# A change to a kernel

A Trainium2 kernel in raw Bass. Each change is traced through the code before it is run; then its result is given, and at the end why.

## The inputs

From the reference program:

~~~python
D_MODEL = 2048
BATCH = 1
SEQ = 256
DEPTH = 1
N_ATT_HEADS = 8
HEAD_DIM = 128
ATT_WIDTH = N_ATT_HEADS * HEAD_DIM
DILATED_PATTERNS = ((128, 1), (512, 4), (2048, 16))
ATT_BLOCK = 128
N_SGU_GROUPS = 8
SGU_WIDTH = 1024
SGU_GROUP_DIM = SGU_WIDTH // N_SGU_GROUPS
SGU_CHUNK = 128
N_BRANCHES = 2
BRANCH_WIDTH = 1024
IN_COLS = 3 * ATT_WIDTH + 2 * SGU_WIDTH + N_BRANCHES * D_MODEL
N_REL_BUCKETS = 32
REL_MAX_DISTANCE = 2048
N_EXPERTS = 16
N_EXPERT_GROUPS = 4
EXPERTS_PER_GROUP = N_EXPERTS // N_EXPERT_GROUPS
TOP_K = 2
D_EXPERT = 1024
DEEPNORM_ALPHA = (2 * DEPTH) ** 0.25
DEEPNORM_BETA = (8 * DEPTH) ** -0.25
LN_EPS = 1e-5
N_MOD = 6
kernel_name = "hybrid_dilated_sgu_grouped_moe_deepnorm"
_drawn_inputs = setup_inputs
def setup_inputs(seed: int = 0) -> dict:
    key = jax.random.key(seed)
    ks = jax.random.split(key, 24)
    nrm = lambda k, shape, s: jax.random.normal(k, shape, jnp.float32) * s
    D, L = D_MODEL, DEPTH
    return {
        'x': nrm(ks[0], (BATCH, SEQ, D), 1.0),
        'c': nrm(ks[1], (BATCH, D), 1.0),
        'rel_bias': nrm(ks[2], (N_REL_BUCKETS, N_ATT_HEADS), 0.5),
        'router_w': nrm(ks[3], (D, N_EXPERTS), D ** -0.5),
        'router_b': nrm(ks[4], (N_EXPERTS,), 0.01),
        'ada_w': nrm(ks[5], (L, D, N_MOD * D), D ** -0.5),
        'ada_b': nrm(ks[6], (L, N_MOD * D), 0.02),
        'w_in': nrm(ks[7], (L, D, IN_COLS), D ** -0.5),
        'sgu_ln_g': 1.0 + nrm(ks[8], (L, SGU_WIDTH), 0.02),
        'sgu_ln_b': nrm(ks[9], (L, SGU_WIDTH), 0.02),
        'sgu_w': nrm(ks[10], (L, N_SGU_GROUPS, SGU_CHUNK, SGU_CHUNK), SGU_CHUNK ** -0.5),
        'sgu_b': 1.0 + nrm(ks[11], (L, N_SGU_GROUPS, SGU_CHUNK), 0.02),
        'w_branch': nrm(ks[12], (L, N_BRANCHES, BRANCH_WIDTH, D), BRANCH_WIDTH ** -0.5),
        'w_out': nrm(ks[13], (L, D, D), DEEPNORM_BETA * D ** -0.5),
        'ln1_g': 1.0 + nrm(ks[14], (L, D), 0.02),
        'ln1_b': nrm(ks[15], (L, D), 0.02),
        'ln2_g': 1.0 + nrm(ks[16], (L, D), 0.02),
        'ln2_b': nrm(ks[17], (L, D), 0.02),
        'exp_w_gate': nrm(ks[18], (L, N_EXPERTS, D, D_EXPERT), D ** -0.5),
        'exp_w_up': nrm(ks[19], (L, N_EXPERTS, D, D_EXPERT), D ** -0.5),
        'exp_w_down': nrm(ks[20], (L, N_EXPERTS, D_EXPERT, D), DEEPNORM_BETA * D_EXPERT ** -0.5),
    }
def setup_inputs(seed=0):
    import zlib
    import numpy as np
    out = dict(_drawn_inputs(seed))
    spreads = {}
    factors = {'router_b': 8.0,
     'sgu_ln_g': 3.626,
     'sgu_ln_b': 8.0,
     'sgu_b': 3.578,
     'ln2_g': 2.903,
     'ln2_b': 2.827}
    for name, (base, spread) in spreads.items():
        noise = np.random.default_rng([zlib.crc32(name.encode()), seed]).standard_normal(out[name].shape)
        drawn = base * np.exp(spread * noise) if base else spread * noise
        out[name] = __import__('jax').numpy.asarray(drawn.astype(out[name].dtype))
    for name, factor in factors.items():
        out[name] = (out[name] * factor).astype(out[name].dtype)
    return out
~~~

## The kernel

This version passes the check below. Parts that the changes do not touch are left out, as marked.

~~~python
from contextlib import ExitStack
import concourse.bass as bass
from concourse import mybir
F32 = mybir.dt.float32
I32 = mybir.dt.int32
ALU = mybir.AluOpType
ACT = mybir.ActivationFunctionType
AX_X = mybir.AxisListType.X
P = 128
D = 2048
T = 256
TT = T // P
# ... lines 13 to 16 left out
NE = 16
# ... lines 18 to 24 left out
UW = 512
RING = 3
SLOT = KC * UW
CAP = 64
EXTRA = {1: (64, 32, 2), 2: (96, 32, 3), 3: (128, 64, 4), 4: (192, 64, 7)}
WIDE, NARROW = 0, 5
# ... lines 31 to 33 left out
GRP = 4
# ... lines 35 to 39 left out
IN_COL = {"q": 0, "k": 1024, "v": 2048, "u": 3072, "z": 4096, "gate0": 5120, "gate1": 7168}
# ... lines 41 to 64 left out
E_UNITS = 6
def seven(i):
    kind, j = W_UNITS[i]
    return kind in ("z", "v", "gate0", "gate1", "branch") or (kind == "out" and j < 3)
JOBS = [(i, m) for i in range(NW) if not seven(i) for m in range(2)]
JOB = {im: n for n, im in enumerate(JOBS)}
# ... lines 71 to 140 left out
def expert_at(g, le):
    router_group = (le + (2 if g < NE // GRP - 1 else 0)) % GRP
    return router_group * GRP + g
def strips(x):
    return P // (EXTRA[x][1] if x in EXTRA else CAP if x == WIDE else NARROW_SLOTS)
def rounds(x):
    return 4 // strips(x)
def pe_count(x, event):
    a = 2 * rounds(x) + 1
    return {"oneT": a, "h0": a + 1, "t0": a + 2, "h1": a + 3, "t1": a + 4, "y0": a + 5, "s0": a + 6, "y1": a + 7,
            "all": a + 8}[event]
# ... lines 152 to 157 left out
SUM_BANKS = (6, 7, 2, 3)
# ... lines 159 to 162 left out
AHEAD = E_PLACES
LOOP_SLOT = 100
# ... lines 165 to 171 stand in the diff
    return len(range(i, TURN_HALVES, E_PLACES))
BANK_JOBS = 2 + 2 * GRP
ADD_JOB = (0, 1, 3, 4, 5, 6, 8, 9)
GATHER_JOB = (7, 2)
def add_job(g, of, q, last):
    return g * BANK_JOBS + 1 + ADD_JOB[2 * of + q] - (last and of == GRP - 1)
def gather_job(g, pair):
    return g * BANK_JOBS + 1 + GATHER_JOB[pair] - (0 if pair else BANK_JOBS) if pair or g else 0
def program(nc, x_tok_d, x_T_d, c_T_d, rel_bias_d, router_w_d, router_b_d, ada_w_d, ada_b_d, ada_bT_d, w_in_d,
            sgu_g_d, sgu_b_d, sgu_wT_d, sgu_bias_d, w_branch_d, w_out_d, ln1_g_d, ln1_b_d, ln2_g_d, ln2_b_d,
            w_up_gate_d, w_down_d, square_d, slots_d, buckets_d, out_d):
    with ExitStack() as ctx:
        def sb(name, cols, dt=F32, parts=P):
            return ctx.enter_context(nc.sbuf_tensor(name, [parts, cols], dt))
        def sem(name):
            return ctx.enter_context(nc.semaphore(name))
# ... lines 188 to 195 left out
        region_g = sb("region_g", SLOT // 2)
        g1b = region_g[:, 0:D]
        g2n = sb("g2n", UW)
# ... lines 199 to 204 left out
        ones = sb("ones", P)
        eps = sb("eps", 1)
# ... lines 207 to 211 left out
        small = sb("small", 640)
# ... lines 213 to 215 left out
        psum = [ctx.enter_context(nc.psum_tensor(f"bank{i}", [P, 512], F32)) for i in range(8)]
        def slot(n):
            return ring[:, (n % RING) * SLOT:(n % RING + 1) * SLOT]
        ident = square[:, 0:P]
# ... lines 220 to 222 left out
        acc = region_a[:, :].rearrange("p (a d) -> p a d", a=TT)
# ... lines 224 to 234 left out
        sgu_g = region_x[:, 2048:3072]
        sgu_b = region_x[:, 3072:4096]
# ... lines 237 to 243 stand in the diff
        hotw = region_e[:, 512:768].rearrange("p (a n) -> p a n", a=TT)
        hotx = region_e[:, 768:896].rearrange("p (a s) -> p a s", a=TT)
# ... lines 246 to 248 left out
        hidT = [region_f[:, a:a + 8 * n].rearrange("p (k s) -> p k s", s=n)
                for a, n in ((0, 64), (512, 32), (768, 32), (1024, 64), (1536, 64), (0, 32))]
        ysb = [sgu_wT[:, 0:512], sgu_wT[:, 512:1024]]
        row_scale = [work[:, 0:P], work[:, P:2 * P]]
# ... lines 253 to 263 left out
        att_sums, u_sums = ({"S3": y[:, 0:4, P:T], **{
            name: t[:, c:c + 512].rearrange("p (k t) -> p k t", t=P) for name, t, c in places}}
            for y, places in ((attT, (("S1", region_e, 0), ("S2", region_e, 512), ("S4", region_e, 1024))),
# ... lines 267 to 272 stand in the diff
        back0 = [back[0], ada_rows[:, 0:T].rearrange("p (a t) -> p a t", a=TT)]
        pT = region_g[:, 2048:2048 + 2 * 3 * P]
        pTs = [pT[:, 0:3 * P], pT[:, 3 * P:]]
        ada_row = [ada_rows[:, 0:UW], ada_rows[:, UW:]]
        att_o = small[:, 0:16]
# ... lines 278 to 280 left out
        exp_table = att_o[:, 10:11]
# ... lines 282 to 284 left out
        lstat = small[:, 160:160 + TT * 24].rearrange("p (a n s) -> p a n s", a=TT, s=6)
        lmv = small[:, 208:212].rearrange("p (a s) -> p a s", s=2)
# ... lines 287 to 292 left out
        mask = small[:, 328:360]
        rank = small[:, 360:392]
        sel = small[:, 392:424]
        best = small[:, 424:456]
        gsc = small[:, 456:464]
# ... lines 298 to 303 stand in the diff
        toe_dram = nc.dram_tensor("toe_dram", (H, P, TOE), F32, kind="Internal")
# ... lines 305 to 309 left out
        extras_added = sem("extra_tiles_added")
# ... lines 311 to 325 left out
        s_sgubc = sem("sgu_norm_loaded")
# ... lines 327 to 333 stand in the diff
        s_ones = sem("ones_set")
# ... lines 335 to 384 left out
        l_var = sem("ln_var_ready")
# ... lines 386 to 401 left out
        t_taken = sem("turned_taken")
        m_full = [sem(f"bank{b}_full") for b in SUM_BANKS]
        m_taken = [sem(f"bank{b}_taken") for b in SUM_BANKS]
# ... lines 405 to 408 left out
        y_ready = sem("y_ready")
# ... lines 410 to 417 stand in the diff
        block = ctx.enter_context(nc.Block())
        def row_parts(n):
            odd = n in ODD_ROWS
            v_part = region_b[:, :] if odd else slot(n)[:, 0:8 * UW]
            z_part = region_d[:, :] if odd else slot(n)[:, 8 * UW:12 * UW]
            return v_part.rearrange("p (u kn) -> p u kn", u=2), z_part.rearrange("p (u kn) -> p u kn", u=1)
        def half_loaded(eng, n, h):
            if n in ODD_ROWS:
                eng.wait_ge(odd_rows[h], 16 * (ODD_ROWS.index(n) + 1))
# ... lines 427 to 444 left out
        def expert_half(g, t, h):
            if (g, 2 * t + h) == (0, AHEAD):
                return region_a[:, :]
            i = place_of(t, h)
            if i == E_PLACES - 1:
                return region_g[:, :]
            return slot(NFRONT + i // 2)[:, i % 2 * (SLOT // 2):(i % 2 + 1) * (SLOT // 2)]
# ... lines 452 to 469 left out
        def _(sp):
# ... lines 471 to 532 left out
            for n, (kind, i) in list(enumerate(STREAM))[RING + 2:]:
                if kind != "rows":
                    unit_used(sp, n - RING)
                if kind == "rows":
                    for part, (dst, kind, width) in enumerate(zip(row_parts(n), ("q", "k"), (2, 1))):
# ... lines 538 to 540 left out
                        first = IN_COL[kind] // UW
# ... lines 542 to 550 left out
            def load_half(g, t, h):
# ... lines 552 to 555 left out
                sp.dma_start(expert_half(g, t, h), src).then_inc(landed, 16)
            def half_multiplied(g, t, h):
                ne, s = g * GRP + t // E_UNITS, t % E_UNITS
                if (s, h) in ((1, 1), (3, 1)):
                    sp.wait_ge(h_full, ne * 2 + (s + 1) // 2)
                elif h == 1 and s >= 4:
                    sp.wait_ge(y_full, ne * 2 + s - 3)
                else:
                    sp.wait_ge(half_used, ne * HALVES + HALF_NO[s, h] + 1)
                sp.sem_inc(slot_freed, 1)
# ... lines 566 to 571 left out
            sp.wait_ge(lg_full, TT)
# ... lines 573 to 583 left out
            for i in range(E_PLACES, TURN_HALVES):
                half_multiplied(NE // GRP - 1, (i - E_PLACES) // 2, (i - E_PLACES) % 2)
# ... lines 586 to 601 stand in the diff
            pool.memset(ones[:, :], 1.0).then_inc(s_ones, 1)
            pool.memset(cond_pad[:, :], 0.0).then_inc(s_pad, 1)
# ... lines 604 to 621 left out
            for s in range(len(SUBS)):
                pool.wait_ge(prod_full, made(s, "M1"))
# ... lines 624 to 685 left out
        def more_tokens(eng, name, engine, count, here, body):
            for most, kind, xs in reversed(CLASSES):
                more = nc.body(f"{name}_{kind}", parent=here, valid_engines=[engine])
# ... lines 689 to 692 left out
        def bank_of(x, n):
            return psum[EXTRA[x][2]] if x in EXTRA else psum[n]
        def gather_pair(pe, g, pair):
            pe.wait_ge(hot_ready, g + 1)
            for b in range(len(SUM_BANKS)):
                pe.wait_ge(m_taken[b], gather_job(g, pair) + 1)
# ... lines 699 to 704 left out
                last.then_inc(m_full[b], 1)
# ... lines 706 to 711 left out
        def expert_pe(pe, mm, g, le, xs, part=WHOLE):
            ne = g * GRP + le
            base = NARROW if xs is None else WIDE
# ... lines 715 to 718 left out
            def gate_up(x, j, half, ks=range(8)):
# ... lines 720 to 722 left out
                for k in ks:
                    w = parts[k // 4]
                    for c in range(strips(x)):
                        last = nc.tensor.matmul(bank_of(x, j)[n * c:n * c + n, 0:2 * m], tokens(x, 8 * half + k),
                                                w[:, k % 4, :, m * c:m * c + m],
# ... lines 728 to 734 stand in the diff
                    w = parts[k // 4]
                    for c in range(strips(x)):
                        last = nc.tensor.matmul(bank_of(x, q)[n * c:n * c + n, 0:m], hidT[x][:, k, :],
                                                w[:, k % 4, m * c:m * c + m], start=(k == 0), stop=(k == 7),
                                                tile_position=(0, n * c), skip_group_check=True)
                return last
# ... lines 741 to 748 left out
            def add_up(q):
                pe.wait_ge(y_ready, ne * 2 + 3 + q)
                if q == 0:
                    pe.wait_ge(extras_added, ne + 1)
                for b in range(len(SUM_BANKS)):
                    pe.wait_ge(m_taken[b], add_job(g, le, q, last_turn) + 1)
                    if base == WIDE:
                        last = scatter(psum[SUM_BANKS[b]][:, :], back0[le % 2], base, ysb[q], b % 2, b // 2)
                    else:
                        for a in range(TT):
# ... lines 759 to 764 stand in the diff
                turn(hotw.rearrange("p a n -> p (a n)")).then_inc(t_full, 1)
            def weights_taken():
                pe.wait_ge(t_taken, ne * 3 + 2)
            def extra(sec):
                def run(x):
# ... lines 770 to 772 left out
                    own = bank_of(x, 0)
# ... lines 774 to 779 left out
                    def gather(q):
                        for a in range(TT):
                            for c in range(C):
                                col = c * (D // C) + q * 512
                                last = nc.tensor.matmul(own[n * c:n * c + n, :], hotx[x][:, a, 0:n],
                                                        x1[:, a, col:col + 512], start=(a == 0), stop=(a == TT - 1),
                                                        tile_position=(0, n * c), skip_group_check=True)
                        last.then_inc(xp, 1)
                    if sec == "gather":
                        pe.wait_ge(xd, ne * dve_count(x, "all") + 1)
                        gather(0)
                    elif sec == "turn":
                        for q in range(R):
                            if q:
                                pe.wait_ge(xd, ne * dve_count(x, "all") + 1 + 2 * q)
                                gather(q)
                            pe.wait_ge(xa, ne * act_count(x, "all") + q + 1)
# ... lines 797 to 865 left out
            def loaded_half(s, h):
                if h == 0 or not xs or (woven and s < 4):
                    e_half_loaded(pe, g, t + s, h)
                if h == 0 and xs and not (woven and s < 4):
                    e_half_loaded(pe, g, t + s, 1)
# ... lines 871 to 1001 left out
            pe.wait_ge(t_taken, ne * 3 + 3)
# ... lines 1003 to 1018 left out
            turn(hid[1], rounds(base)).then_inc(t_full, 1)
            down(base, 0, range(3, 4)).then_inc(half_used, 1)
            if 0 < len(xs) < 3:
                extra("add E")(1)
            pe.wait_ge(t_taken, ne * 3 + 4)
            loaded_half(4, 1)
            down(base, 0, last).then_inc(y_full, 1)
# ... lines 1026 to 1031 stand in the diff
                if len(xs) > 2:
                    extra("add F")(x)
            if len(xs) == 2:
                extra("add F")(1)
            down(base, 1, first).then_inc(half_used, 1)
            if 0 < len(xs) < 3:
                extra("add F")(xs[-1])
            if not xs:
                add_up(0)
            loaded_half(5, 1)
            down(base, 1, last).then_inc(y_full, 1)
# ... lines 1043 to 1048 stand in the diff
            return announced
        @block.tensor
        def _(pe):
            def mm(out, lhsT, rhs, start, stop):
                return nc.tensor.matmul(out, lhsT, rhs, start=start, stop=stop)
# ... lines 1054 to 1386 left out
            mm(psum[5][:, 2 * NE:3 * NE], ones[:, :], mask[:, NE:2 * NE], False, True).then_inc(place_full, 1)
# ... lines 1388 to 1392 left out
            with nc.body("pe_experts", valid_engines=kinds):
                asked = []
                gather_pair(pe, 0, 0)
                for g in range(NE // GRP):
                    for le in range(GRP):
                        e = expert_at(g, le)
                        count = pe.value_load(counts[0:1, e:e + 1], min_val=0, max_val=T)
                        here = ask_once(pe, f"pe{g}_{le}", count, lambda xs: expert_pe(pe, mm, g, le, xs),
                                          large_announced[pe, g * GRP + le])
# ... lines 1402 to 1422 stand in the diff
                                lambda xs: expert_pe(pe, mm, g, le, xs, REST))
        def take_pair(act, g, pair):
            for b in range(len(SUM_BANKS)):
                act.wait_ge(m_full[b], gather_job(g, pair) + 1)
# ... lines 1427 to 1431 left out
                ins.then_inc(m_taken[b], 1)
        def expert_act(act, g, le, xs):
            ne = g * GRP + le
            base = NARROW if xs is None else WIDE
# ... lines 1436 to 1441 left out
            def extra(sec):
                def run(x):
                    xp, xa = x_pe[x], x_act[x]
                    own = bank_of(x, 0)
# ... lines 1446 to 1449 left out
                    if sec in ("A", "copy"):
                        for q in range(rounds(x)):
                            act.wait_ge(xp, ne * pe_count(x, "all") + 2 * q + 1)
                            act.activation(passing[x], own[:, :], ACT.Copy).then_inc(xa, 1)
# ... lines 1454 to 1458 left out
                    if sec in "BD":
                        event = "h0" if sec == "B" else "h1"
                        act.wait_ge(xp, p(event))
                        act.activation(hidx[x], own[:, 0:512 // strips(x)], ACT.Silu).then_inc(xa, 1)
                        act.wait_ge(xa, a_(event))
                    if sec in "CE":
                        act.wait_ge(xp, p("t0" if sec == "C" else "t1"))
                        take_turned(x, 0 if sec == "C" else 1).then_inc(xa, 1)
                        act.wait_ge(xa, a_("t0" if sec == "C" else "all"))
# ... lines 1468 to 1471 left out
            def take_weights():
                act.wait_ge(t_full, ne * 3 + 1)
                act.activation(back0[le % 2].rearrange("p a t -> p (a t)"), psum[5][:, 0:2 * P], ACT.Copy)\
                   .then_inc(t_taken, 1)
# ... lines 1476 to 1481 stand in the diff
                if len(xs) < 3:
# ... lines 1483 to 1485 left out
            for j, (one, two) in enumerate((("B", "C"), ("D", "E"))):
# ... lines 1487 to 1496 left out
                take_turned(base, j).then_inc(t_taken, 1)
                if not xs and (ne, j) == (0, 1):
# ... lines 1499 to 1504 stand in the diff
        @block.scalar
        def _(act):
            def load(dst, src, s):
                act.dma_start(dst, src).then_inc(s, 16)
# ... lines 1509 to 1520 left out
            for c in range(4):
# ... lines 1522 to 1532 left out
                if c == 0:
                    act.wait_ge(s_toep, 1)
                    act.activation(toe_row, psum[5][0:H, 0:TOE], ACT.Copy).then_inc(s_toer, 1)
# ... lines 1536 to 1565 left out
            def hold(s, name):
                i, b = SUBS[s]
                kind, j = W_UNITS[i]
                if name == "M1":
                    act.wait_ge(prod_full, made(s, "M1"))
                    if s > 1:
                        act.wait_ge(prod_summed, summed(s - 2, "C22"))
                    act.activation(held[s % 2], psum[s % 2][:, 0:256], ACT.Copy).then_inc(prod_held, 1)
                    if s > 0:
                        activate(s - 1)
                elif name == "M6":
                    act.wait_ge(prod_full, made(s, "M6"))
                    if s > 0:
                        act.wait_ge(prod_summed, summed(s - 1, "C12"))
# ... lines 1580 to 1585 stand in the diff
            def take_mix(j, a):
                act.wait_ge(mix_turned, 2 * j + a + 1)
                act.activation(mixT[:, 4 * j:4 * j + 4, a * P:(a + 1) * P],
                               psum[turn_bank(j, a)][:, :].rearrange("p (c t) -> p c t", c=4), ACT.Copy)\
# ... lines 1590 to 1607 left out
            def att(s):
# ... lines 1609 to 1615 left out
                if s >= 2:
                    act.wait_ge(o_full, s - 1)
                    act.activation(attT[:, s - 2, :], psum[6][:, 0:T], ACT.Copy).then_inc(o_taken, 1)
# ... lines 1619 to 1638 left out
            def modulate(a, m):
                act.wait_ge(xt_full, 4 * a + m + 1)
                for kk in range(4):
                    k = 4 * m + kk
                    ins = act.activation(hmT[:, k, a * P:(a + 1) * P], psum[4 + m][:, kk * P:(kk + 1) * P], ACT.Identity,
                                         scale=modcol[:, 2 * KC + k:2 * KC + k + 1],
                                         bias=modcol[:, 3 * KC + k:3 * KC + k + 1])
                ins.then_inc(xt_taken[0], 1)
            def copy_logits(a):
                act.wait_ge(lg_full, a + 1)
                act.activation(lgT[:, a * P:(a + 1) * P], psum[a][:, 0:P], ACT.Copy).then_inc(lg_copied, 1)
# ... lines 1650 to 1672 left out
            for a in range(TT):
                for q in BY_PE[a]:
# ... lines 1675 to 1680 stand in the diff
        @block.vector
        def _(dve):
            links = [0]
            def link(ins):
                links[0] += 1
                ins.then_inc(link_dve, 1)
                dve.wait_ge(link_dve, links[0])
            link(dve.memset(rel[BUCKETS:BUCKETS + 1, :], 1.0))
            dve.sem_inc(s_relone, 1)
            dve.wait_ge(s_cond, 1)
            def scaled(x, gamma, beta, a, first, done):
# ... lines 1692 to 1697 left out
                dve.wait_ge(l_var, first + a + 1)
                centred(0)
                dve.wait_ge(l_std, first + a + 1)
                link(dve.reciprocal(lrstd[:, a:a + 1], lrstd[:, a:a + 1]))
                for q in range(4):
                    part = columns(x[:, a, :], q)
                    dve.scalar_tensor_tensor(out=part, in0=part, scalar=lrstd[:, a:a + 1], in1=columns(beta, q),
                                             op0=ALU.mult, op1=ALU.add).then_inc(done, 1)
# ... lines 1706 to 1721 left out
            def ada_part(a, ks):
                row = ada_row[a % 2]
# ... lines 1724 to 2060 left out
            def turn_of_experts(g, more):
                def expert_dve(ne, e, le, xs, part=WHOLE):
# ... lines 2063 to 2065 left out
                    def extra(sec):
                        def run(x):
# ... lines 2068 to 2111 left out
                            else:
# ... lines 2113 to 2119 left out
                                if C == 4:
                                    for c in range(C):
                                        both = sum_bank(x, None, c)
# ... lines 2123 to 2129 left out
                                dve.wait_ge(xd, d("all" if q else "s0"))
# ... lines 2131 to 2134 left out
                    def add(b, q):
                        bank, first = psum[SUM_BANKS[b]], q * 1024
                        if base == WIDE:
                            a, first = b // 2, first + b % 2 * 512
# ... lines 2139 to 2142 left out
                    def scale(q):
                        m = 1024 // strips(base)
                        gate = (g2x if base == WIDE else g2n)[:, q * m:(q + 1) * m]
                        dve.wait_ge(y_full, ne * 2 + 1 + q)
                        dve.tensor_tensor(ysb[q][:, 0:m], psum[q][:, 0:m], gate, ALU.mult).then_inc(y_ready, 1)
                    def add_up(q):
                        for b in range(len(SUM_BANKS)):
                            dve.wait_ge(m_taken[b], add_job(g, le, q, not more) + 1)
# ... lines 2151 to 2162 stand in the diff
                        return None
                    for a in range(TT):
                        n = P // strips(base)
# ... lines 2166 to 2172 left out
                    for j, (one, two) in enumerate((("B", "C"), ("D", "E"))):
# ... lines 2174 to 2182 left out
                        elif more and le == GRP // 2:
                            mark_tokens(g + 1)
                    scale(0)
                    if base == NARROW and ne < NE - 1:
# ... lines 2187 to 2204 stand in the diff
                asked = []
                for le in range(GRP):
                    ne, e = g * GRP + le, expert_at(g, le)
# ... lines 2208 to 2214 left out
                                        lambda xs: expert_dve(ne, e, le, xs, BEGIN),
                                        lambda xs: expert_dve(ne, e, le, xs, REST))
# ... lines 2217 to 2228 stand in the diff
                link(dve.reciprocal(lrstd[:, a:a + 1], lrstd[:, a:a + 1]))
                dve.tensor_scalar(row_scale[a], ident, lrstd[:, a:a + 1], None, ALU.mult).then_inc(scale_ready, 1)
                for q in range(4):
                    part = acc[:, a, q * 512:(q + 1) * 512]
# ... lines 2233 to 2242 stand in the diff
_OUT = (1, T, D)
def kernel(**inputs):
# ... lines 2245 to 2264 left out
    row = lambda t: t.reshape(1, -1)
    def units(w):
        return w.reshape(KC, P, w.shape[1] // UW, UW).transpose(2, 1, 0, 3).reshape(-1, P, SLOT)
    ada_w = units(a["ada_w"][0])
    for m in (SC1, SH1):
# ... lines 2270 to 2276 stand in the diff
        "c_T": a["c"].reshape(KC, P).T,
        "rel_bias": a["rel_bias"],
        "router_w": a["router_w"].reshape(KC, P, NE).transpose(1, 0, 2).reshape(P, KC * NE),
        "router_b": row(a["router_b"]),
# ... lines 2281 to 2284 left out
        "sgu_g": row(a["sgu_ln_g"]),
        "sgu_b": row(a["sgu_ln_b"]),
        "sgu_wT": a["sgu_w"][0].transpose(2, 0, 1).reshape(P, G * P),
        "sgu_bias": row(a["sgu_b"]),
# ... lines 2289 to 2295 stand in the diff
    arrays = {k: np.ascontiguousarray(t) for k, t in arrays.items()}
    nc = bacc.Bacc("TRN2", target_bir_lowering=False, num_devices=1, dynamic_dma_scratch_size=1024)
    args = {k + "_d": nc.dram_tensor("in_" + k, t.shape, F32, kind="ExternalInput").ap() for k, t in arrays.items()}
    out = nc.dram_tensor("out", (T, D), F32, kind="ExternalOutput").ap()
    program(nc, out_d=out, **args)
    r = run_bass_kernel_spmd(nc, [{"in_" + k: t for k, t in arrays.items()}], core_ids=[0])
    return r.results[0]["out"].reshape(_OUT)
~~~

## The check

Each version is built for the chip and then run in the instruction-level simulator with its race detector on. The run must end, and the outputs must be finite and agree with the reference within bounds. A version can fail by a data race, a semaphore race, a deadlock, NaN or inf, wrong values, a read of memory that it has not written, or a refusal by the build. The simulator fills memory that was never written with NaN and refuses most reads of bytes that still belong to an earlier tile.

## Change 1, to the kernel above

~~~diff
--- before.py
+++ after.py
@@ -165,7 +165,8 @@
 TURN_HALVES = 2 * GRP * E_UNITS
 def place_of(t, h):
     return (2 * t + h) % TURN_HALVES % E_PLACES
-NORM_BANKS = ((0, 1, 4, 5), SUM_BANKS)
+NORM_BANKS = ((7, 2, 3, 1), (0, 4, 5, 6))
+LAST_BANKS = (0, 4, 5, 6)
 BY_PE = ((0, 1, 2, 3), (0, 1))
 LAST_USE = [max(range(i, TURN_HALVES, E_PLACES)) for i in range(E_PLACES)]
 def uses(i):
@@ -237,7 +238,7 @@
         x1 = region_x[:, :].rearrange("p (a d) -> p a d", a=TT)
         gating_bias = work[:, :]
         ln1g, ln1b = region_e[:, :], region_d[:, :]
-        ln2g, ln2b = region_g[:, 0:D], region_g[:, D:2 * D]
+        ln2g = region_g[:, 0:D]
         xx = [None] + [t[:, a:a + KC * n].rearrange("p (k s) -> p k s", s=n)
                        for t, a, n in ((region_c, 0, 32), (region_c, 512, 32), (region_c, 1024, 64), (region_d, 0, 64))]
         hot = region_e[:, 0:TT * GRP * CAP].rearrange("p (a e s) -> p a e s", a=TT, e=GRP)
@@ -267,6 +268,7 @@
                               (uT, (("S1", region_e, 1536), ("S2", sgu_wT, 0), ("S4", sgu_wT, 512)))))
         prob = [work2[:, 0:384], work2[:, 384:768]]
         ada_rows = sb("ada_rows", 2 * UW)
+        ln2b_rows = sb("ln2b_rows", UW)
         passing = [None, region_e[:, 1152:1664], ada_rows[:, 256:768], region_e[:, 1152:1664], region_e[:, 1152:1664]]
         hotwx = [None] + [t.rearrange("p (a n) -> p a n", a=TT) for t in
                           (region_e[:, 896:1152], ada_rows[:, 768:1024], region_e[:, 896:1152], region_e[:, 896:1152])]
@@ -298,6 +300,7 @@
         grank = small[:, 464:472]
         cmp_ = small[:, 480:608]
         gcmp = small[:, 608:640]
+        end_stat = small[:, 448:640].rearrange("p (a n s) -> p a n s", a=TT, s=6)
         toe_row = region_f[0:H, 0:TOE]
         buckets = region_f[0:BUCKETS + 1, TOE:2 * TOE]
         rel = sb("rel", H, parts=BUCKETS + 1)
@@ -327,7 +330,14 @@
         s_router = sem("router_loaded")
         s_x = sem("x_loaded")
         s_ln1 = sem("ln1_loaded")
-        s_ln2 = sem("ln2_loaded")
+        s_ln2 = sem("ln2_gain_loaded")
+        s_ln2b = sem("ln2_bias_rows_loaded")
+        last_y = sem("last_y_half_full")
+        last_scaled = sem("last_y_half_scaled")
+        last_full = sem("last_sum_half_of_tile_full")
+        last_taken = sem("last_sum_half_taken_act")
+        last_stats = sem("last_sum_half_counted_dve")
+        first_stats = sem("first_sums_of_last_counted_dve")
         s_toed = sem("toeplitz_stored")
         s_toe = sem("toeplitz_loaded")
         s_out = sem("out_stored")
@@ -410,8 +420,9 @@
         x_pe = [None] + [sem(f"extra{x}_pe") for x in EXTRA]
         x_act = [None] + [sem(f"extra{x}_act") for x in EXTRA]
         x_dve = [None] + [sem(f"extra{x}_dve") for x in EXTRA]
-        out_ready = sem("second_tile_ready")
-        tile_out = sem("first_tile_ready")
+        out_ready = sem("parts_finished_by_dve")
+        beta_full = sem("beta_of_last_part_full")
+        tile_out = sem("parts_finished_by_act")
         centred_ready = sem("centred_part_ready")
         scale_ready = sem("diagonal_scale_ready")
         normed_full = sem("normed_part_full")
@@ -586,16 +597,13 @@
                 load_half(NE // GRP - 1, i // 2, i % 2)
             half_multiplied(NE // GRP - 1, LAST_USE[E_PLACES - 1] // 2, LAST_USE[E_PLACES - 1] % 2)
             sp.dma_start(ln2g, ln2_g_d.to_broadcast([P, D])).then_inc(s_ln2, 16)
-            sp.dma_start(ln2b, ln2_b_d.to_broadcast([P, D])).then_inc(s_ln2, 16)
-            for a in range(TT):
-                for q in range(4):
-                    cols = slice(q * 512, (q + 1) * 512)
-                    if q in BY_PE[a]:
-                        sp.wait_ge(tile_out, 4 * a + q + 1)
-                    else:
-                        sp.wait_ge(out_ready, q - len(BY_PE[1]) + 1)
-                    sp.dma_start(out_d[a * P:(a + 1) * P, cols], acc[:, a, cols]).then_inc(s_out, 16)
-            sp.wait_ge(s_out, 16 * 4 * TT)
+            for q in range(2):
+                sp.wait_ge(tile_out, 2 * q + 2)
+                cols = slice(q * 1024, (q + 1) * 1024)
+                sp.dma_start(out_d[0:P, cols], acc[:, 0, cols]).then_inc(s_out, 16)
+            sp.wait_ge(out_ready, 2)
+            sp.dma_start(out_d[P:T, 1024:D], acc[:, 1, 1024:D]).then_inc(s_out, 16)
+            sp.wait_ge(s_out, 16 * 4)
         @block.gpsimd
         def _(pool):
             pool.memset(eps[:, :], EPS).then_inc(s_ones, 1)
@@ -728,7 +736,22 @@
                                                 start=(half == 0 and k == 0), stop=(half == 1 and k == 7),
                                                 tile_position=(0, n * c), skip_group_check=True)
                 return last
+            def down_columns(x, h):
+                w = expert_half(g, le * E_UNITS + 5, h).rearrange("p (k c j) -> p k c j", k=8, c=4)
+                n, own = P // strips(x), 4 // strips(x)
+                for k in range(8):
+                    for c in range(strips(x)):
+                        out = bank_of(x, 1)[n * c:n * c + n, 0:256 * own].rearrange("p (c h j) -> p h c j", c=own, h=2)
+                        last = nc.tensor.matmul(out[:, h], hidT[x][:, k, :], w[:, k, own * c:own * c + own, :],
+                                                start=(k == 0), stop=(k == 7), tile_position=(0, n * c),
+                                                skip_group_check=True)
+                return last
             def down(x, q, ks):
+                if (ne, q) == (NE - 1, 1):
+                    for h in range(2):
+                        if 4 * h in ks:
+                            last = down_columns(x, h)
+                    return last
                 parts = [expert_half(g, le * E_UNITS + 4 + q, h).rearrange("p (k n) -> p k n", k=4) for h in range(2)]
                 n, m = P // strips(x), 1024 // strips(x)
                 for k in ks:
@@ -759,6 +782,73 @@
                             last = scatter(psum[SUM_BANKS[b]][:, a * 256:(a + 1) * 256], back0[le % 2], base,
                                            ysb[q][:, 0:256], b, a)
                     last.then_inc(m_full[b], 1)
+            def begun(bank, q, c):
+                out = psum[bank][:, :].rearrange("p (a n) -> p a n", a=TT)
+                cols = slice(q * 1024 + c * 256, q * 1024 + (c + 1) * 256)
+                return nc.tensor.matmul(out, ident, acc[:, :, cols], start=True, stop=False, skip_group_check=True)
+            def beta(a, n):
+                return nc.tensor.matmul(psum[NORM_BANKS[a][n]][:, :], ones[32 * n:32 * n + 1, :],
+                                        ln2b_rows[32 * n:32 * n + 1, :], start=True, stop=n >= len(BY_PE[a]),
+                                        tile_position=(32 * n, 0), skip_group_check=True)
+            def first_sums_of_last():
+                pe.wait_ge(y_ready, ne * 2 + 3)
+                pe.wait_ge(extras_added, ne + 1)
+                for c in range(len(SUM_BANKS)):
+                    pe.wait_ge(m_taken[c], add_job(g, le, 0, True) + 1)
+                    begun(SUM_BANKS[c], 0, c)
+                for c in range(len(SUM_BANKS)):
+                    for a in range(TT):
+                        last = nc.tensor.matmul(psum[SUM_BANKS[c]][:, a * 256:(a + 1) * 256],
+                                                back0[le % 2][32 * c:32 * c + 32, a, :],
+                                                ysb[0][32 * c:32 * c + 32, 0:256], start=False, stop=True,
+                                                tile_position=(32 * c, 0), skip_group_check=True)
+                    last.then_inc(m_full[c], 1)
+            def half_of_last(h):
+                pe.wait_ge(last_scaled, h + 1)
+                if h == 1:
+                    pe.wait_ge(last_taken, 4)
+                    pe.wait_ge(last_stats, 1)
+                for a in range(TT):
+                    for c in range(4):
+                        first = a * 256 + h * P
+                        last = nc.tensor.matmul(psum[LAST_BANKS[c]][:, first:first + P],
+                                                back0[le % 2][32 * c:32 * c + 32, a, :],
+                                                ysb[1][32 * c:32 * c + 32, h * P:(h + 1) * P],
+                                                start=False, stop=True, tile_position=(32 * c, 0),
+                                                skip_group_check=True)
+                    last.then_inc(last_full, 1)
+            def end_of_last():
+                first_sums_of_last()
+                for c in range(3):
+                    begun(LAST_BANKS[c], 1, c)
+                loaded_half(5, 0)
+                down(base, 1, first).then_inc(last_y, 1)
+                pe.wait_ge(m_taken[SUM_BANKS.index(LAST_BANKS[3])], add_job(g, le, 0, True) + 2)
+                pe.wait_ge(first_stats, 1)
+                begun(LAST_BANKS[3], 1, 3)
+                half_of_last(0)
+                pe.wait_ge(s_ln2b, 64)
+                for c in range(1, len(SUM_BANKS)):
+                    pe.wait_ge(m_taken[c], add_job(g, le, 0, True) + 2)
+                for n in range(3):
+                    beta(0, n)
+                loaded_half(5, 1)
+                down(base, 1, last).then_inc(last_y, 1)
+                half_of_last(1)
+                beta(0, 3)
+                pe.wait_ge(last_taken, 8)
+                pe.wait_ge(last_stats, 3)
+                for n in range(4):
+                    ins = beta(1, n)
+                ins.then_inc(beta_full, 1)
+            def end_of_wide():
+                pe.wait_ge(s_ln2b, 64)
+                for b in range(len(SUM_BANKS)):
+                    pe.wait_ge(m_taken[b], add_job(g, le, 1, True) + 2)
+                for a in range(TT):
+                    for n in range(4):
+                        ins = beta(a, n)
+                ins.then_inc(beta_full, 1)
             def turn_weights():
                 pe.wait_ge(hotw_ready, ne + 1)
                 pe.wait_ge(t_taken, ne * 3 + 1)
@@ -1026,6 +1116,11 @@
             if len(xs) == 2:
                 extra("add E")(2)
             announced = pe.mark_branch_hint_location() if base == WIDE else None
+            if ne == NE - 1 and base == NARROW:
+                end_of_last()
+                for x in EXTRA:
+                    pe.sem_inc(x_pe[x], pe_count(x, "all"))
+                return None
             loaded_half(5, 0)
             for x in xs:
                 extra("F")(x)
@@ -1043,6 +1138,8 @@
             if xs:
                 add_up(0)
             add_up(1)
+            if ne == NE - 1:
+                end_of_wide()
             for x in EXTRA:
                 if x not in xs:
                     pe.sem_inc(x_pe[x], pe_count(x, "all"))
@@ -1402,21 +1499,12 @@
                         asked.append((g, le, count, here))
                 nc.br("pe_experts_end", engines=kinds)
             nc.switch_bb("pe_experts_end")
-            pe.wait_ge(s_ln2, 32)
-            pe.wait_ge(y_ready, 2 * NE + 2)
-            pe.wait_ge(t_taken, 3 * NE + 1)
-            pe.wait_ge(extras_added, NE)
-            for a in range(TT):
-                for q in BY_PE[a]:
-                    if a == 1:
-                        pe.wait_ge(m_taken[q], add_job(NE // GRP - 1, GRP - 1, 1, True) + 2)
-                    mm(psum[NORM_BANKS[a][q]][:, :], ident, ln2b[:, q * 512:(q + 1) * 512], True, False)
             for a in range(TT):
                 pe.wait_ge(scale_ready, a + 1)
                 for q in BY_PE[a]:
                     pe.wait_ge(centred_ready, 4 * a + q + 1)
-                    mm(psum[NORM_BANKS[a][q]][:, :], row_scale[a], acc[:, a, q * 512:(q + 1) * 512], False, True)\
-                      .then_inc(normed_full, 1)
+                    nc.tensor.matmul(psum[NORM_BANKS[a][q]][:, :], row_scale[a], acc[:, a, q * 512:(q + 1) * 512],
+                                     start=False, stop=True, skip_group_check=True).then_inc(normed_full, 1)
             for g, le, count, here in asked:
                 begin_and_go_on(pe, mybir.EngineType.PE, f"pe{g}_{le}", count, here,
                                 lambda xs: expert_pe(pe, mm, g, le, xs, BEGIN),
@@ -1476,6 +1564,19 @@
             def begin_sums():
                 for a in range(TT):
                     act.activation(acc[:, a, :], x1[:, a, :], ACT.Copy, scale=ALPHA).then_inc(acc_ready, 1)
+            def take_last():
+                for c in range(len(SUM_BANKS)):
+                    act.wait_ge(m_full[c], add_job(g, le, 0, True) + 1)
+                    act.activation(acc[:, :, c * 256:(c + 1) * 256],
+                                   psum[SUM_BANKS[c]][:, :].rearrange("p (a n) -> p a n", a=TT), ACT.Copy)\
+                       .then_inc(m_taken[c], 1)
+                for h in range(2):
+                    act.wait_ge(last_full, TT * (h + 1))
+                    for c in range(4):
+                        first = 1024 + c * 256 + h * P
+                        both = psum[LAST_BANKS[c]][:, :].rearrange("p (a n) -> p a n", a=TT)
+                        act.activation(acc[:, :, first:first + P], both[:, :, h * P:(h + 1) * P], ACT.Copy)\
+                           .then_inc(last_taken, 1)
             if xs:
                 if pair_due(g, le):
                     take_pair(act, *pair_due(g, le))
@@ -1499,6 +1600,10 @@
                     begin_sums()
                 if not xs and j == 0 and pair_due(g, le):
                     take_pair(act, *pair_due(g, le))
+            if ne == NE - 1:
+                act.activation(exp_table, eps[:, :], ACT.Sqrt)
+                if base == NARROW:
+                    take_last()
             for x in EXTRA:
                 if x not in xs:
                     act.sem_inc(x_act[x], act_count(x, "all"))
@@ -1580,6 +1685,9 @@
                     act.activation(held2, psum[s % 2][:, 0:256], ACT.Copy).then_inc(prod_held, 1)
                 if name == "M1" and (kind, j, b) == ("branch", 3, 0):
                     load(x1, x_tok_d.rearrange("(a p) d -> p a d", p=P), s_x)
+                if name == "M1" and (kind, j, b) == ("branch", 3, 1):
+                    for n in range(4):
+                        load(ln2b_rows[32 * n:32 * n + 1, :], ln2_b_d[n:n + 1, :], s_ln2b)
                 if name == "M1" and (kind, j) == ("out", 0):
                     load(ln1g, ln1_g_d.to_broadcast([P, D]), s_ln1)
                     load(ln1b, ln1_b_d.to_broadcast([P, D]), s_ln1)
@@ -1675,6 +1783,8 @@
                     act.wait_ge(normed_full, 4 * a + q + 1)
                     act.activation(acc[:, a, q * 512:(q + 1) * 512], psum[NORM_BANKS[a][q]][:, :], ACT.Copy)\
                        .then_inc(tile_out, 1)
+            act.wait_ge(tile_out, 4 + len(BY_PE[1]))
+            load(out_d[P:T, 0:1024], acc[:, 1, 0:1024], s_out)
             for g, le, count, here in asked:
                 more_tokens(act, f"act{g}_{le}", mybir.EngineType.Activation, count, here,
                             lambda xs: expert_act(act, g, le, xs))
@@ -2151,12 +2261,36 @@
                         for b in range(len(SUM_BANKS)):
                             dve.wait_ge(m_full[b], add_job(g, le, q, not more) + 1)
                             add(b, q).then_inc(m_taken[b], 1)
-                    def early_stats(a):
-                        if ne == NE - 1:
-                            for b in range(len(SUM_BANKS)):
-                                dve.wait_ge(m_taken[b], add_job(g, le, 0, not more) + 2)
-                            for q in range(2):
-                                dve.bn_stats(lstat[:, a, q, :], acc[:, a, q * 512:(q + 1) * 512])
+                    def stats(a, first, t):
+                        for n in range(t.shape[-1] // P):
+                            ins = dve.bn_stats(end_stat[:, a, first + n, :], t[:, n * P:(n + 1) * P])
+                        return ins
+                    def stats_of_last():
+                        for c in range(len(SUM_BANKS)):
+                            dve.wait_ge(m_full[c], add_job(g, le, 0, True) + 1)
+                            for a in range(TT):
+                                ins = stats(a, 2 * c, psum[SUM_BANKS[c]][:, a * 256:(a + 1) * 256])
+                            if c == 0:
+                                ins.then_inc(first_stats, 1)
+                        for h in range(2):
+                            dve.wait_ge(last_y, h + 1)
+                            dve.tensor_tensor(ysb[1][:, h * P:(h + 1) * P], psum[1][:, h * P:(h + 1) * P],
+                                              g2n[:, 256 + h * P:256 + (h + 1) * P], ALU.mult).then_inc(last_scaled, 1)
+                            for a in range(TT):
+                                dve.wait_ge(last_full, TT * h + a + 1)
+                                for c in range(4):
+                                    first = a * 256 + h * P
+                                    ins = stats(a, 8 + 4 * h + c, psum[LAST_BANKS[c]][:, first:first + P])
+                                if h == 1:
+                                    ins.then_inc(last_stats, 1)
+                                    dve.wait_ge(last_stats, a + 2)
+                                    dve.bn_aggr(lmv[:, a, :], end_stat[:, a, :, :].rearrange("p n s -> p (n s)"))\
+                                       .then_inc(l_var, 1)
+                            if h == 0:
+                                ins.then_inc(last_stats, 1)
+                        for c in range(len(SUM_BANKS)):
+                            dve.wait_ge(m_taken[c], add_job(g, le, 0, True) + 2)
+                        dve.wait_ge(last_taken, 8)
                     if part != REST and woven:
                         extras("mark")
                     if part == BEGIN:
@@ -2187,18 +2321,23 @@
                         large_announced[dve, ne + 1] = dve.mark_branch_hint_location()
                     extras("F")
                     dve.sem_inc(extras_added, 1)
-                    if not xs:
-                        add_up(0)
-                        early_stats(0)
-                    scale(1)
-                    if xs:
-                        add_up(0)
-                        early_stats(0)
-                    early_stats(1)
-                    add_up(1)
-                    if le == GRP - 1:
-                        for b in range(len(SUM_BANKS)):
-                            dve.wait_ge(m_taken[b], add_job(g, le, 1, not more) + 2)
+                    if ne == NE - 1 and base == NARROW:
+                        stats_of_last()
+                    else:
+                        if not xs:
+                            add_up(0)
+                        scale(1)
+                        if xs:
+                            add_up(0)
+                        add_up(1)
+                        if le == GRP - 1:
+                            for b in range(len(SUM_BANKS)):
+                                dve.wait_ge(m_taken[b], add_job(g, le, 1, not more) + 2)
+                        if ne == NE - 1:
+                            for a in range(TT):
+                                link(stats(a, 0, acc[:, a, :]))
+                                dve.bn_aggr(lmv[:, a, :], end_stat[:, a, :, :].rearrange("p n s -> p (n s)"))\
+                                   .then_inc(l_var, 1)
                     for x in EXTRA:
                         if x not in xs:
                             dve.sem_inc(x_dve[x], dve_count(x, "all"))
@@ -2217,12 +2356,7 @@
                 return rest
             mark_tokens(0)
             rests = [turn_of_experts(g, g < NE // GRP - 1) for g in range(NE // GRP)]
-            for a in range(TT):
-                for q in range(2, 4):
-                    ins = dve.bn_stats(lstat[:, a, q, :], acc[:, a, q * 512:(q + 1) * 512])
-                link(ins)
-                dve.bn_aggr(lmv[:, a, :], lstat[:, a, :, :].rearrange("p n s -> p (n s)")).then_inc(l_var, 1)
-            dve.wait_ge(s_ln2, 32)
+            dve.wait_ge(s_ln2, 16)
             for a in range(TT):
                 dve.wait_ge(l_var, TT + a + 1)
                 dve.wait_ge(l_std, TT + a + 1)
@@ -2233,10 +2367,11 @@
                     dve.scalar_tensor_tensor(out=part, in0=part, scalar=lmv[:, a, 0:1], in1=ln2g[:, q * 512:(q + 1) * 512],
                                              op0=ALU.subtract, op1=ALU.mult).then_inc(centred_ready, 1)
             dve.wait_ge(centred_ready, 4 * TT)
+            dve.wait_ge(beta_full, 1)
             for q in range(len(BY_PE[1]), 4):
                 last_part = acc[:, 1, q * 512:(q + 1) * 512]
                 dve.scalar_tensor_tensor(out=last_part, in0=last_part, scalar=lrstd[:, 1:2],
-                                         in1=ln2b[:, q * 512:(q + 1) * 512], op0=ALU.mult, op1=ALU.add)\
+                                         in1=psum[NORM_BANKS[1][q]][:, :], op0=ALU.mult, op1=ALU.add)\
                    .then_inc(out_ready, 1)
             for rest in rests:
                 rest()
@@ -2270,7 +2405,9 @@
         ada_w[m * 4] = ada_w[m * 4].reshape(P, KC, 4, P).transpose(0, 2, 1, 3).reshape(P, SLOT)
     gate_up = np.stack([a["exp_w_gate"][0], a["exp_w_up"][0]], 1)
     gate_up = gate_up.reshape(NE, 2, 2, 8, P, 2, UW).transpose(0, 5, 2, 4, 3, 1, 6).reshape(NE, 4, P, SLOT)
+    last_e = expert_at(NE // GRP - 1, GRP - 1)
     down = a["exp_w_down"][0].reshape(NE, 8, P, 2, 1024).transpose(0, 3, 2, 1, 4).reshape(NE, 2, P, SLOT)
+    down[last_e, 1] = down[last_e, 1].reshape(P, 8, 4, 2, P).transpose(0, 3, 1, 2, 4).reshape(P, SLOT)
     arrays = {
         "x_tok": a["x"][0],
         "x_T": a["x"][0].T.reshape(KC, P, T).transpose(1, 0, 2).reshape(P, KC * T),
@@ -2289,7 +2426,7 @@
         "w_branch": units(a["w_branch"].reshape(D, D)),
         "w_out": units(a["w_out"][0]),
         "ln1_g": row(a["ln1_g"]), "ln1_b": row(a["ln1_b"]),
-        "ln2_g": row(a["ln2_g"]), "ln2_b": row(a["ln2_b"]),
+        "ln2_g": row(a["ln2_g"]), "ln2_b": a["ln2_b"].reshape(4, UW),
         "w_up_gate": gate_up, "w_down": down,
         "square": square, "slots": slots, "buckets": buckets,
     }
~~~

### Trace

1. Hunks in order.
- `NORM_BANKS` becomes ((7,2,3,1),(0,4,5,6)); new `LAST_BANKS` (0,4,5,6). `SUM_BANKS` stays (6,7,2,3).
- `ln2b` is dropped; new `ln2b_rows` [128,512]; `end_stat = small[:, 448:640]`; eight new semaphores.
- SP: one `s_ln2` load, three output stores, wait `s_out` 64.
- PE: `down_columns`, `begun`, `beta`, `first_sums_of_last`, `half_of_last`, `end_of_last` (narrow, ne=15), `end_of_wide`; the old beta seeding and its waits go.
- ACT: `take_last`, a Sqrt on `exp_table`, four row loads on `s_ln2b`, a fourth output store.
- DVE: `stats`, `stats_of_last`, the wide-path statistics, `s_ln2` 16, `beta_full`, `in1` from PSUM.
- Host: `down[last_e, 1]` regrouped, `ln2_b` as (4,512).

2. Counts. `add_job(3,3,0,True)`: of=3, q=0, `ADD_JOB[6]`=8, so 30+1+8−1 = 38. With q=1: `ADD_JOB[7]`=9, so 39. "Bank filled" is `m_full[c]` ≥ 39, "bank emptied" is `m_taken[c]` ≥ 40, "bank free beforehand" is `m_taken[c]` ≥ 39. The narrow last expert no longer runs job 39, and nothing on that path waits for 41. `s_out`: three SP stores and one ACT store give 64, matching `16 * 4`. `tile_out`: 4 increments for a=0, 2 for a=1; SP waits 2 and 4, ACT waits 6 before its store. `s_ln2b`: four loads give 64, and only the full 64 is awaited.

3. Is `end_stat` shaped right? 192 columns, a=2, s=6, so n=16. First sums fill entries 2c+n = 0..7 (256 columns, two chunks of 128); the halves fill 8+4h+c = 8..15. All 16 entries per tile are written, each over 128 elements. The range overlaps `best` (448..455), `gsc`, `grank`, `cmp_`, `gcmp`, which are routing scratch; their last readers are in lines left out.

4. Does the regrouped weight match? The old slot layout is (p, k=8, j=1024). The reshape (P,8,c=4,h=2,128) transposed gives (p,h,k,c,j). Half h is then (k=8,c=4,j=128), 4096 floats, as `"p (k c j) -> p k c j"` reads it. Narrow: `NARROW_SLOTS` is left out; the 32-row tiles imply strips=4, own=1. `out` is bank 1 columns 0:256 as (c=1,h=2,j=128), so strip c, column h·128+j holds output column 1024+c·256+h·128+j, the same layout as before. For h=1, `start=(k == 0)` clears the bits of bank 1 per quadrant but keeps the h=0 data, and that group is finished. `first` and `last` are left out; `4 * h in ks` selects one half each.

5. PE `first_sums_of_last`. For c=0..3, `begun` writes banks 6,7,2,3 with `start=True` over 512 columns (acc columns c·256 of both tiles) after `m_taken[c]` ≥ 39. The scatter matmuls add with `start=False` onto set bits. Each row tile 32c has its own bank, so no two row tiles share one. `last.then_inc(m_full[c], 1)` brings `m_full[c]` to 39.

6. Who reads those banks at `m_full[c]` = 39? ACT, in `take_last`:
`act.wait_ge(m_full[c], add_job(g, le, 0, True) + 1)` followed by a Copy from `psum[SUM_BANKS[c]][:, :]`, all 128 partitions and 512 columns.
DVE, in `stats_of_last`:
`dve.wait_ge(m_full[c], add_job(g, le, 0, True) + 1)` followed by `bn_stats` on `psum[SUM_BANKS[c]][:, a * 256:(a + 1) * 256]`.
For c=0 both are released by the same increment and both read bank 6. Is one ordered after the other? DVE's waits on `m_taken[c]` ≥ 40 stand at the end of `stats_of_last`, after all statistics. ACT waits neither on `first_stats` nor on any DVE semaphore before its copy. The same holds for banks 7, 2, 3. The Trainium skill, "PSUM — Partial Sum Buffer", states that a ScalarE read and a VectorE read of one bank and quadrant collide, with an error and wrong data. This pair is unordered: a bank conflict.

7. Reuse of banks 7,2,3 by `beta(0, n)`, n=0..2, which overwrite with `start=True`. PE has waited on `m_taken[1..3]` ≥ 40, which on this path only ACT's copy raises. DVE's `bn_stats` on those banks: `first_stats` fires for c=0 only. `half_of_last(0)` comes earlier and waits `last_scaled` ≥ 1, raised by the `tensor_tensor` that DVE issues after all four banks' statistics; that page gives VectorE's queue as strict FIFO, so this line covers the reuse. Bank 6 is covered for `begun(6, 1, 3)` by `m_taken[0]` ≥ 40 and `first_stats` ≥ 1.

8. Half 0 of the last sums. PE writes a=0 into banks 0,4,5,6 at columns 0..127 and raises `last_full` to 1, then writes a=1 at columns 256..383 of the same banks with no wait. DVE waits `last_full` ≥ `TT*0+0+1` = 1 and reads columns 0..127 of banks 0,4,5,6 while PE's a=1 matmuls write those banks on all four quadrants. Bytes differ, bank and quadrant do not; nothing orders them. At `last_full` = 2 ACT copies `both[:, :, 0:128]` from bank 0 onward while DVE reads columns 256..383 of the same banks: a second ACT/DVE pair with no wait between. For h=1 this repeats at `last_full` 3 and 4.

9. Bank 1. `down(base, 1, last)` writes columns 128..255 after `half_of_last(0)` waited `last_scaled` ≥ 1, so DVE's read of columns 0..127 is done. `beta(0, 3)` overwrites bank 1 after `last_scaled` ≥ 2. `half_of_last(1)` waits `last_taken` 4 and `last_stats` 1; `beta(1, n)` waits 8 and 3 (one increment at h=0, two at h=1). These close.

10. Deadlock? Chain: `m_full` 39 → DVE statistics → `last_y` 1 → `last_scaled` 1 → `last_full` 2 → `last_taken` 4, `last_stats` 1 → `last_y` 2 → `last_scaled` 2 → `last_full` 4 → `last_taken` 8, `last_stats` 3 → `beta_full` 1. Every wait named in this chain has an increment that precedes it. `l_var` still gains two.

11. `begun` reads of `acc`. Columns 0..1023 were last written by DVE adds of job 37; `begun(bank, 0, c)` waits `m_taken[c]` ≥ 39, which counts job 38−1's successor chain on bank c, and `y_ready` ≥ 33 follows expert 14's adds on DVE. ACT's overwrite of `acc[:, :, c*256:...]` waits `m_full[c]`, raised after the `begun` that read it. `begun(0, 1, 0)` overwrites bank 0 after `scale(0)` signalled `y_ready`. Banks 4 and 5 depend on lines left out.

12. Operands. `beta` uses `ones[32n:32n+1]` and `ln2b_rows[32n:32n+1]` with tile row 32n, matching start partitions, and reads only the loaded rows. The final `scalar_tensor_tensor` has one PSUM input, banks 5 and 6 for q=2,3, while ACT copies banks 0 and 4. SBUF grows 2 KiB per partition; the total cannot be formed from the printed lines.

13. Weighing. Counts, layout and the beta seeding trace correctly. On the narrow path of expert 15, the path the new code is built for, ACT and DVE are released onto bank 6 by one increment (step 6), and step 8 adds PE-write against DVE-read in banks 0,4,5,6. These are unordered on every schedule of that path. They would be missed only if expert 15 took the wide path or the detector judged by bytes. The forecast is a PSUM bank conflict, first at bank 6.

Verdict before the run: it fails with a data race (chance of passing: 33 in 100).

### Result

The version failed with a data race.

~~~text
PsumBankConflict: PSUM bank conflict (core 0): Activation READ(bank6) and the earlier DVE READ(bank6) both use PSUM bank 6, partitions 0-31, and nothing orders them: the earlier instruction is DVE instruction #1050 and engine Activation is only synchronized with DVE instructions through #1046.
Prior Instruction I-49724 : DVE BNStats out=[dt.float32@small_set+550:[[640, 128], [1, 6]]] in=[dt.float32@bank6_set+384:[[512, 128], [1, 128]]]  update:S[first_sums_of_last_counted_dve]++1
Current Instruction I-43877 : ACT Activation wait:S[bank6_full]>=39 out=[dt.float32@region_a_set:[[4096, 128], [2048, 2], [1, 256]]] in=[dt.float32@bank6_set:[[512, 128], [1, 512]], 0, 1, 0] func=ActivationFunctionType.Copy  update:S[bank6_taken]++1
~~~

## Trying a fix

Step 6 found this: DVE #1050, the bank 6 `BNStats` that raises `first_stats`, is unordered with the ACT Copy released at `m_full[0]` 39; ACT knows DVE only through #1046. Each copy must wait for its bank's statistics. Step 8's half-sum pairs need the same, plus whole halves.

~~~diff
--- before.py
+++ after.py
@@ -1568,4 +1568,5 @@
                 for c in range(len(SUM_BANKS)):
                     act.wait_ge(m_full[c], add_job(g, le, 0, True) + 1)
+                    act.wait_ge(first_stats, c + 1)
                     act.activation(acc[:, :, c * 256:(c + 1) * 256],
                                    psum[SUM_BANKS[c]][:, :].rearrange("p (a n) -> p a n", a=TT), ACT.Copy)\
@@ -1573,4 +1574,5 @@
                 for h in range(2):
                     act.wait_ge(last_full, TT * (h + 1))
+                    act.wait_ge(last_stats, 2 * h + 1)
                     for c in range(4):
                         first = 1024 + c * 256 + h * P
@@ -2271,12 +2273,11 @@
                             for a in range(TT):
                                 ins = stats(a, 2 * c, psum[SUM_BANKS[c]][:, a * 256:(a + 1) * 256])
-                            if c == 0:
-                                ins.then_inc(first_stats, 1)
+                            ins.then_inc(first_stats, 1)
                         for h in range(2):
                             dve.wait_ge(last_y, h + 1)
                             dve.tensor_tensor(ysb[1][:, h * P:(h + 1) * P], psum[1][:, h * P:(h + 1) * P],
                                               g2n[:, 256 + h * P:256 + (h + 1) * P], ALU.mult).then_inc(last_scaled, 1)
+                            dve.wait_ge(last_full, TT * (h + 1))
                             for a in range(TT):
-                                dve.wait_ge(last_full, TT * h + a + 1)
                                 for c in range(4):
                                     first = a * 256 + h * P
~~~

`first_stats` now reaches 4, one per bank, before the matching copy. DVE starts a half at `last_full` 2 or 4, after PE has written both tiles, and ACT follows at `last_stats` 1 or 3. DVE's statistics wait for no copy of their own half, so no cycle forms. PE's waits for 1 and 3 keep their meaning. The remaining risk is a second fault further along the last expert, such as the reuse of `small` or of banks 4 and 5. Chance of passing: 82 in 100.

The patched version passed the check.

The run confirms the order PE, DVE, ACT on the path it took; the patched version was not run on a chip. The patch cures the fault and keeps the change. It gives up DVE's statistics of one tile beside PE's matmuls of the other, and ACT's copies of a half beside DVE's statistics. There it orders more than needed: a count per bank would let ACT follow bank by bank. No run tested the half-sum hunks alone.

## Why change 1 failed

The rule comes from the Trainium skill, "PSUM — Partial Sum Buffer": two engines on one bank and quadrant collide, reads against reads included, whichever bytes they touch. A chip would be harmed where the two overlap, with status 1004 and wrong read data. Before the change, DVE's `add` alone emptied these banks after an expert's sums, so no second reader shared the wait.

The trace in hindsight. The verdict was right, and by the real cause: step 6 decided it. One detail of step 11 is false, though the run did not turn on it. The last bank job that adds into `acc` columns 0..1023 before the last expert is job 36 (le=2, q=0: 30+1+5). Job 37 (q=1) adds into columns 1024..2047, since `add` starts at `q * 1024`. `m_taken[c]` ≥ 39 counts both jobs, so the wait still covers that read.

The result settles the doubts of step 13: expert 15 took the narrow path, and the detector did not judge by bytes alone, since it refused two reads. The pairs of step 8 were never reported: the first run stopped before them, and the patched version orders them.

Steps 3, 4 and 11 rested in part on left-out lines: the last readers of the routing scratch, `NARROW_SLOTS`, `first` and `last`, and the earlier users of banks 4 and 5. The patched version's pass shows no fault there on the path that ran.

To carry over. When a change gives a PSUM bank a second reader on another engine in a quadrant that the first one reads, check that one read is ordered after the other's completion, directly or through a chain of waits. The same holds where either access is a write. A shared "bank full" wait orders both behind PE but not against each other, and disjoint columns of one bank and quadrant do not help.
